# A change to a kernel

A Trainium2 kernel in raw Bass. Each change is traced through the code before it is run; then its result is given, and at the end why.

## The inputs

From the reference program:

~~~python
D_MODEL = 1024
BATCH = 1
SEQ = 256
DEPTH = 2
GRID_W = 64
CTX_LEN = 256
N_MIXERS = 2
HEAD_DIM = 64
N_HEADS = D_MODEL // HEAD_DIM
A_KV_HEADS = 4
A_GROUPS = N_HEADS // A_KV_HEADS
A_WINDOW = 128
A_BLOCK = 128
A_INNER = N_HEADS * HEAD_DIM
A_KV_DIM = A_KV_HEADS * HEAD_DIM
A_IN_DIM = 2 * A_INNER + 2 * A_KV_DIM
B_KH_MAX = 8
B_KW = 16
B_QW = 16
B_REG_W = 2 * B_KW
B_INNER = N_HEADS * HEAD_DIM
B_IN_DIM = 4 * B_INNER
ROPE_BASE = 10000.0
LN_EPS = 1e-5
NEG_INF = -1e30
DEEPNORM_ALPHA = (2.0 * DEPTH) ** 0.25
DEEPNORM_BETA = (8.0 * DEPTH) ** -0.25
N_LAYERS_A = (DEPTH + 1) // 2
N_LAYERS_B = DEPTH // 2
DEPTH_2 = 1
D_MIX = D_MODEL
D_ATTN = D_MIX // 2
N_HEADS_2 = D_ATTN // HEAD_DIM
D_CONV = D_MIX - D_ATTN
D_IN = 3 * D_ATTN + 2 * D_CONV
CONV_WIDTH = 31
DILATED_BRANCHES = ((128, 1), (512, 4), (2048, 16))
ATTN_BLOCK = 128
N_GROUPS = 4
EXPERTS_PER_GROUP = 8
N_EXPERTS = N_GROUPS * EXPERTS_PER_GROUP
TOP_K_INNER = 2
D_EXPERT = D_MODEL // 2
MOE_BLOCK = 256
def setup_inputs(seed=0):
    out = dict(first_inputs(seed))
    for name, value in second_inputs(seed + 1).items():
        if name != "x":
            out[name + "_2"] = value
    return out
def setup_inputs(seed=0):
    import zlib
    import numpy as np
    out = dict(_drawn_inputs(seed))
    spreads = {}
    factors = {'b_ada': 8.0,
     'a_sink': 8.0,
     'b_rel_bias': 4.073,
     'b_mod_2': 5.274,
     'g_norm1_2': 8.0,
     'conv_b_2': 6.868,
     'conv_ln_g_2': 8.0,
     'conv_ln_b_2': 8.0,
     'g_norm2_2': 4.923,
     'b_router_group_2': 8.0,
     'b_router_expert_2': 8.0}
    for name, (base, spread) in spreads.items():
        noise = np.random.default_rng([zlib.crc32(name.encode()), seed]).standard_normal(out[name].shape)
        drawn = base * np.exp(spread * noise) if base else spread * noise
        out[name] = __import__('jax').numpy.asarray(drawn.astype(out[name].dtype))
    for name, factor in factors.items():
        out[name] = (out[name] * factor).astype(out[name].dtype)
    return out
~~~

## The kernel

This version passes the check below. Parts that the changes do not touch are left out, as marked.

~~~python
from contextlib import ExitStack
import numpy as np
import concourse.bass as bass
from concourse import mybir
F32 = mybir.dt.float32
I32 = mybir.dt.int32
ACT = mybir.ActivationFunctionType
ALU = mybir.AluOpType
AX = mybir.AxisListType
P = 128
D = 1024
KT = D // P
S = 256
C = 256
T = S + C
NH = 16
HD = 64
KVH = 4
GRID_W = 64
KW = 16
REL_W, REL_H = 2 * KW - 1, 15
PADW = 2 * GRID_W - 1
BROWS = 6
# ... lines 24 to 35 left out
def const_layout():
    at, n = {}, 0
    for name, w in (("ident", P), ("fold", 3), ("eps", 2), ("mean", P), ("before", P), ("dist", 2 * S),
                    ("mult", 2 * S), ("col", GRID_W), ("slot", CAP), ("desc", NE),
# ... lines 40 to 43 left out
def constants():
    at, n = const_layout()
    out = np.zeros((P, n), np.float32)
    def put(name, a):
        out[:, at[name][0]:at[name][1]] = np.asarray(a, np.float32).reshape(a.shape[0], -1)
# ... lines 49 to 61 left out
    sub = np.arange(P) % HD
# ... lines 63 to 73 left out
    put("col", np.where((kc >= first) & (kc < first + KW), 0.0, -BIG)[:, ::-1])
    put("slot", np.tile(np.arange(CAP), (P, 1)))
    put("desc", np.tile(NE - np.arange(NE), (P, 1)))
    put("fold", np.arange(P)[:, None] % 32 == np.arange(3)[None, :])
# ... lines 78 to 86 left out
def chunk_plan():
    plan = []
    for stage, src, l, columns in (
            ("ada0", "w_ada", 0, range(4)), ("a_in", "a_w_in", 0, range(3)),
            ("ada0", "w_ada", 0, (4, 5)),
            ("a_in", "a_w_in", 0, (3, 4)),
            ("ada1", "w_ada", 1, range(4)), ("a_out", "a_w_out", 0, range(2)), ("ada1", "w_ada", 1, (4, 5)),
            ("b_in", "b_w_in", 0, range(8)),
            ("mod_a", "w_mod_2", 0, range(4)), ("b_out", "b_w_out", 0, range(2)), ("mod_a", "w_mod_2", 0, (4, 5)),
            ("c_in", "w_in_2", 0, (4, 3, 0, 1, 2)),
            ("mod_b", "w_mod_2", 0, range(6, 12)), ("c_out", "w_out_2", 0, range(2))):
        plan += [(stage, src, l, c) for c in columns]
# ... lines 99 to 132 left out
AHEAD = 3
def halves(un, n):
    return sum(-(-len(u[3]) // 2) for u in un[:n])
def build(nc, IN, consts_dram, relpad, out):
    CA, CN = const_layout()
    with ExitStack() as ctx:
        def sb(name, shape, dt=F32):
            return ctx.enter_context(nc.sbuf_tensor(name, shape, dt))
# ... lines 141 to 145 left out
        H = sb("H", [P, KT, T])
        U = sb("U", [P, KT * T])
        Q = sb("Q", [P, KT * T])
        G = sb("G", [P, KT * T])
        K = sb("K", [P, KT * T])
        prob = sb("prob", [P, AHEAD, 2 * T])
        probT = sb("probT", [P, 2 * T])
# ... lines 153 to 156 left out
        mod = sb("mod", [P, 2, 24, 2])
# ... lines 158 to 164 left out
        ps = ctx.enter_context(nc.psum_tensor("ps", [P, 8, 512], F32))
# ... lines 166 to 173 left out
        ident, meanm, before = cs("ident"), cs("mean"), cs("before")
        eps_ln, eps_rms = cs("eps")[:, 0:1], cs("eps")[:, 1:2]
        xrows = Q[:, :].rearrange("p (t f) -> p t f", t=4)
        vrows = K[:, 0:2 * P].rearrange("p (t f) -> p t f", t=2)
        crows = K[0:CONV_W, 512:512 + HID]
        uT = U[:, :].rearrange("p (j t) -> p j t", j=KT)
# ... lines 180 to 182 left out
        kTa = K[:, 0:1024].rearrange("p (j t) -> p j t", j=2)
        kSa = K[:, 1024:2048].rearrange("p (j t) -> p j t", j=2)
        va = K[:, 2048:3072].rearrange("p (t f) -> p t f", t=4)
        qTb = Q[:, 0:2048].rearrange("p (j t) -> p j t", j=KT)
        gTb = Q[:, 2048:4096].rearrange("p (j t) -> p j t", j=KT)
        kTb = K[:, :].rearrange("p (j t) -> p j t", j=KT)
        vb = G[:, :].rearrange("p (t f) -> p t f", t=4)
        sq = Q[:, :].rearrange("p (j t) -> p j t", j=KT)
        rstd = prob[:, 0, 0:512]
        mixT = U[:, 0:2048].rearrange("p (j t) -> p j t", j=KT)
        h1T = U[:, 2048:4096].rearrange("p (j t) -> p j t", j=KT)
        qTc = K[:, 0:1024].rearrange("p (j t) -> p j t", j=4)
        kTc = K[:, 1024:2048].rearrange("p (j t) -> p j t", j=4)
        vcr = K[:, 2048:3072].rearrange("p (t f) -> p t f", t=2)
        sigb = K[:, 3072:4096].rearrange("p (j t) -> p j t", j=4)
        GLU_W = CONV_W - 1 + S
        glu = G[:, 0:4 * GLU_W].rearrange("p (j t) -> p j t", j=4)
        convo = G[:, 2048:3072].rearrange("p (j t) -> p j t", j=4)
        csq = G[:, 3072:4096].rearrange("p (j t) -> p j t", j=4)
        sq2 = Q[:, 0:2048].rearrange("p (j t) -> p j t", j=KT)
        h2T = Q[:, 2048:4096].rearrange("p (j t) -> p j t", j=KT)
        yacc = U[:, 0:2048]
        h2rows = U[:, 2048:4096].rearrange("p (t f) -> p t f", t=2)
        pick = flat[:, 0:2 * P].rearrange("p (t s) -> p t s", t=2)
        wpick = flat[:, 2 * P:4 * P].rearrange("p (t s) -> p t s", t=2)
        wpickT = flat[:, 4 * P:6 * P]
        xg = prob[:, 0, :].rearrange("p (j s) -> p j s", j=KT)
# ... lines 210 to 216 stand in the diff
        rbias = flat[:, 9 * P:9 * P + 36]
        keysel = H[:, 0, S:S + 2 * NE].rearrange("p (t e) -> p t e", t=2)
        wsel = H[:, 1, S:S + 2 * NE].rearrange("p (t e) -> p t e", t=2)
        ones = H[:, 2, S:S + P]
        table_in = sem("table_in")
        cst_in, vec_in, sink_in = sem("cst_in"), sem("vec_in"), sem("sink_in")
        x_in, taps_in, taps_ok = [sem("x_in"), sem("ctx_in")], sem("taps_in"), sem("taps_ok")
        rel_in, rel_out, rel_zero = sem("rel_in"), sem("rel_out"), sem("rel_zero")
        full = [sem(f"full{i}") for i in range(SLOTS)]
        pe_vec, vec_ok = sem("pe_vec"), sem("vec_ok")
        pe_x, x_ok = sem("pe_x"), sem("x_ok")
        sil_ok = sem("sil_ok")
        st = {n: sem(n + "_done") for n in ("ada0", "a_in", "a_out", "ada1", "b_in", "b_out", "mod_a", "c_in",
                                            "c_out", "mod_b")}
        tk = {(n, e): sem(f"{n}_taken_{e}") for n in ("a_in", "b_in", "c_in") for e in ("act", "dve")}
        tk.update({(n, "dve"): sem(f"{n}_taken_dve") for n in ("a_out", "b_out", "c_out")})
        mod_ok, u_ok = sem("mod_ok"), sem("u_ok")
# ... lines 234 to 236 left out
        for L in "abc":
            for n in ("scores", "max", "exp", "prob", "turned", "copied", "pv", "o"):
                at[L, n] = sem(f"{L}_{n}")
# ... lines 240 to 254 left out
        row_ok, col_done = sem("row_ok"), sem("col_done")
        CHUNKS = {"ada0": 0, "ada1": 6, "mod_a": 12, "mod_b": 18}
# ... lines 257 to 262 left out
        UN = {L: units(L) for L in "abc"}
# ... lines 264 to 269 left out
        for s in ("ada0", "ada1", "mod_a", "mod_b"):
# ... lines 271 to 275 left out
        def chunk(n, c):
            second, first = isinstance(n, int) and n == 1, isinstance(n, int) and n == 0
            if second and c < SLOTS // 2:
                return (K, G, Q)[c][:, :].rearrange("p (k n) -> p k n", k=KT), extra_in, 16 * SLOTS // 2
# ... lines 280 to 284 left out
        def _(sp):
            def load_bias(heads):
                sp.wait_ge(rel_out, 16)
                sp.wait_ge(at["a", "max"], len(UN["a"]))
                for h in heads:
                    if h >= 4:
                        sp.wait_ge(bias_used, 2 * (h // 2 - 1))
                    for half in range(2):
                        first = (h * REL_H + BROWS - 1 - half) * PADW
                        src = bass.AP(relpad.tensor, first, [[1, GRID_W], [PADW, BROWS], [1, GRID_W]])
                        sp.dma_start(bias[half * 64:half * 64 + 64, h % 4].rearrange("p (r c) -> p r c", r=BROWS),
                                     src).then_inc(bias_in[h % 4], 16)
            CF = CA["mean"][0]
            sp.dma_start(cst[:, 0:CF], consts_dram[:, 0:CF]).then_inc(cst_in, 16)
            for n, (stage, src, l, c) in enumerate(PLAN):
                if n - SLOTS == PLACE["b_in"][2]:
                    load_bias(range(4))
                if n - SLOTS == PLACE["mod_a"][0]:
# ... lines 303 to 306 left out
                w = IN[src][l, :, c * COLS:(c + 1) * COLS].rearrange("(k p) n -> p k n", p=P)
# ... lines 308 to 331 left out
            def stream(n, pair):
                load_pair(n, pair * 2, lambda c: sp.wait_ge((gate_done, up_done, down_done)[c // 2], n))
            load_pair(2, 4, lambda c: sp.wait_ge(*((up_done, 1), (down_done, 1), (down_done, 1),
                                                   (up_done, 2), (down_done, 2), (down_done, 2))[c]))
            with sp.Fori(3, PAIRS) as pair:
                stream(pair, pair)
            sp.wait_ge(peak_ok, 1)
            most = sp.value_load(peak[:, :], min_val=0, max_val=S)
            with ExitStack() as passes:
                for r in range(1, PASSES):
                    passes.enter_context(sp.If(most > CAP * r))
                    with sp.Fori(0, PAIRS) as pair:
                        stream(r * PAIRS + pair, pair)
# ... lines 345 to 348 left out
        def _(pool):
# ... lines 350 to 362 left out
            def mask_bias(p):
                for h in (2 * p, 2 * p + 1):
                    pool.wait_ge(bias_in[h % 4], 32 * (h // 4 + 1))
                    tile = bias[:, h % 4].rearrange("p (r c) -> p r c", r=BROWS)
                    pool.tensor_tensor(tile, tile, cs("col").unsqueeze(1).broadcast_to([P, BROWS, GRID_W]),
# ... lines 368 to 376 left out
        def _(pe):
            mm, tr = nc.tensor.matmul, nc.tensor.transpose
# ... lines 379 to 397 left out
                    for t in range(2):
                        last = tr(ps[:, 1 + j % 4, t * P:(t + 1) * P], xrows[:, 2 * half + t, j * P:(j + 1) * P], ident)
                    last.then_inc(pe_x, 1)
            def stream(stage, c, bank):
                n = PLACE[stage][c]
                landed(n)
                for i in range(2):
                    for t in range(4):
                        k = 2 * t + i
                        last = mm(ps[32 * t:32 * t + 32, bank, :], sil[:, k, :], slot(n)[:, k, :],
                                  start=(i == 0), stop=(i == 1))
# ... lines 409 to 417 stand in the diff
                for c in chunks:
                    stream(stage, c, banks[c % 2])
                    if c != chunks[0]:
                        fold(stage, c - 1, v0, nv, to)
                fold(stage, chunks[-1], v0, nv, to)
            pe.wait_ge(sil_ok, 1)
            stream("ada0", 0, 5)
            turn_rows(0)
            stream("ada0", 1, 6)
            fold("ada0", 0, 0, 2, 7)
            turn_rows(1)
            turn_taps()
            stream("ada0", 2, 5)
            fold("ada0", 1, 0, 2, 7)
            stream("ada0", 3, 6)
            fold("ada0", 2, 0, 2, 7)
            fold("ada0", 3, 0, 2, 7)
            def in_proj(stage, src, widths, after=None):
                jobs = JOBS[stage]
                seen = -1
                for i, (kind, m, c, col, _) in enumerate(jobs):
# ... lines 439 to 446 left out
                    for k in range(KT):
# ... lines 448 to 450 left out
                        if kind == "v":
                            t = m[1] if stage == "b_in" else m
                            wid = 256 if stage == "a_in" else 512
                            last = mm(ps[:, b, 0:wid], src[:, k, t * P:(t + 1) * P], w[:, col:col + wid],
                                      start=(k == 0), stop=(k == KT - 1))
                        else:
                            wid = widths[kind]
                            last = mm(ps[:, b, 0:wid], w[:, col:col + P], src[:, k, 0:wid],
# ... lines 459 to 468 left out
            def beside(i):
                rotate(i)
                if i == 13:
                    pe.wait_ge(rope_ok, 10)
                    modulation("ada0", (4, 5), 0, 2, (5, 6), 4)
            def rotate(i):
                if 1 <= i <= 10:
                    r = i - 1
                    if r == 0:
                        pe.wait_ge(table_in, 32)
                    pe.wait_ge(tk["a_in", "act"], r + 1)
                    if r >= 2:
                        pe.wait_ge(rope_ok, r - 1)
                    src = qT[:, r, 0:S] if r < 8 else kTa[:, r - 8, 0:S]
                    mm(ps[:, 4 + r % 2, 0:S], rotm, src, start=True, stop=True).then_inc(rot_done, 1)
# ... lines 484 to 490 stand in the diff
                    if n >= 2:
                        pe.wait_ge(at[L, "exp"], n - 1)
                    for x in range(2):
                        h = 2 * p + x
# ... lines 495 to 502 stand in the diff
                        for x in range(2):
                            last = tr(ps[:, 4 + i // 2, (i % 2) * S + x * P:(i % 2) * S + (x + 1) * P],
                                      prob[:, n % AHEAD, x * T + i * P:x * T + (i + 1) * P], ident)
# ... lines 506 to 511 stand in the diff
                        if i % 2 == 0:
                            pe.wait_ge(at[L, "copied"], halves(un, n) + i // 2 + 1)
                        for x in range(2):
                            last = mm(ps[x * HD:(x + 1) * HD, 6 + n % 2, 0:P], v_of(2 * p + x, kt),
                                      probT[:, i * S + x * P:i * S + (x + 1) * P],
                                      start=(i == 0), stop=(i == len(kts) - 1))
                    last.then_inc(at[L, "pv"], 1)
            def half(h):
                return slice((h % 2) * HD, (h % 2) * HD + HD)
            def q_a(h, kind, qb):
                c0 = (0 if kind == "lat" else S) + qb * P
                return qT[half(h), h // 2, c0:c0 + P]
            def k_a(h, kts):
                kv = h // (NH // KVH)
                src = kTa if kv % 2 == h % 2 else kSa
                return src[half(h), kv // 2, kts[0] * P:(kts[-1] + 1) * P]
            def v_a(h, kt):
                kv = h // (NH // KVH)
                return va[:, kt, kv * HD:(kv + 1) * HD]
            pe.wait_ge(rope_ok, 10)
# ... lines 532 to 538 stand in the diff
                    if m % 4 == 0:
                        landed(n)
                    if m >= 4 and ks[0] == 0:
                        pe.wait_ge(tk[stage, "dve"], m - 3)
                    for k in ks:
                        last = mm(ps[:, m % 4, 0:width], slot(n)[:, k, (m % 4) * P:(m % 4 + 1) * P], src[:, k, 0:width],
                                  start=(k == 0), stop=(k == KT - 1))
                    if k == KT - 1:
                        last.then_inc(st[stage], 1)
                if late < KT:
                    for m in range(4):
                        part(m, range(late))
                    pe.wait_ge(nm["lnc", "out"], 4)
                    for m in range(4):
                        part(m, range(late, KT))
                for m in range(4 if late < KT else 0, KT):
                    part(m, range(KT))
            def feature_sum(bank, mat, src, n, width, ready, done):
                for j in range(n):
                    pe.wait_ge(ready, j + 1)
                    last = mm(ps[:, bank, 0:width], mat, src[:, j, 0:width], start=(j == 0), stop=(j == n - 1))
                last.then_inc(done, 1)
            def norm_stats(N, src, width, before, gates):
                feature_sum(4, meanm, H, KT, width, before, nm[N, "mean"])
                stage, v0, nv = gates
                for c in (4, 5):
                    stream(stage, c, (3, 6)[c % 2])
                feature_sum(5, meanm, src, KT, width, nm[N, "sq"], nm[N, "var"])
# ... lines 567 to 573 stand in the diff
            norm_stats("lna", sq, T, tk["a_out", "dve"], ("ada1", 0, 2))
            in_proj("b_in", uT, {"q": S, "k": T, "g": S})
            pe.wait_ge(tk["b_in", "dve"], sum(j[4] == "dve" for j in JOBS["b_in"]))
            pe.wait_ge(tk["b_in", "act"], sum(j[4] == "act" for j in JOBS["b_in"]))
# ... lines 578 to 586 stand in the diff
            norm_stats("lnb", sq, S, tk["b_out", "dve"], ("mod_a", 2, 1))
            feature_sum(4, meanm, sq2, KT, S, nm["rms1", "sq"], nm["rms1", "var"])
            in_proj("c_in", h1T, {"a": S, "b": S, "q": S, "k": S})
# ... lines 590 to 600 stand in the diff
            feature_sum(4, meanm, convo, 4, S, conv_ok, nm["lnc", "mean"])
            stream("mod_b", 4, 3)
            fold("mod_b", 3, 2, 1, 6)
            feature_sum(2, meanm, csq, 4, S, nm["lnc", "sq"], nm["lnc", "var"])
            stream("mod_b", 5, 5)
            fold("mod_b", 4, 2, 1, 6)
            fold("mod_b", 5, 2, 1, 6)
            pe.wait_ge(at["c", "o"], len(UN["c"]))
            pe.wait_ge(nm["lnc", "std"], 1)
            out_proj("c_out", mixT, S, late=4)
            feature_sum(4, meanm, sq2, KT, S, nm["rms2", "sq"], nm["rms2", "var"])
            pe.wait_ge(rt_in, 64)
            for t in range(2):
                for k in range(KT):
                    if t == 0:
                        pe.wait_ge(nm["rms2", "out"], k + 1)
                    last = mm(ps[:, 0, t * 64:t * 64 + 36], h2T[:, k, t * P:(t + 1) * P], wr[:, k, :],
# ... lines 618 to 627 left out
            mm(ps[:, 5, 0:NE], before, sel[:, 0, :], start=True, stop=True)
            mm(ps[:, 5, NE:2 * NE], ones, sel[:, 0, :], start=True, stop=False)
            mm(ps[:, 5, NE:2 * NE], before, sel[:, 1, :], start=False, stop=True)
            mm(ps[:, 5, 64:64 + NE], ones, sel[:, 0, :], start=True, stop=False)
            mm(ps[:, 5, 64:64 + NE], ones, sel[:, 1, :], start=False, stop=True).then_inc(ranks, 1)
            def gather(n):
                pe.wait_ge(pick_ok, n + 1)
                for j in range(KT):
                    for t in range(2):
                        last = mm(ps[:, j // 4, (j % 4) * P:(j % 4 + 1) * P], h2rows[:, t, j * P:(j + 1) * P],
# ... lines 638 to 640 left out
            def scatter(n):
                pe.wait_ge(wturn_ok, n + 1)
                for m in range(KT):
                    last = mm(ps[:, (7, 2, 3, 0)[m // 2], (m % 2) * S:(m % 2 + 1) * S], yrows[:, m * P:(m + 1) * P],
# ... lines 645 to 647 left out
            def experts(r, pair, first=False, final=False):
# ... lines 649 to 653 left out
                for i, done in enumerate((gate_done, up_done)):
                    for x in range(2):
                        pe.wait_ge(*chunk(n, 2 * i + x)[1:])
                    for k in range(KT):
                        for x in range(2):
                            last = mm(ps[x * CAP:(x + 1) * CAP, 2 + i, :], xg[:, k, x * CAP:(x + 1) * CAP],
# ... lines 660 to 682 left out
                for k in range(4):
                    for c in range(2):
                        for x in range(2):
                            last = mm(ps[x * CAP:(x + 1) * CAP, 5 + c, :], hidT[:, k, x * CAP:(x + 1) * CAP],
# ... lines 687 to 718 left out
        def _(act):
            a = nc.scalar.activation
            row = 0
            for name, n in VEC:
                src = IN[name]
                names = "a b" if len(src.shape) == 2 else "b"
                flat = src.rearrange("a b -> (a b)") if len(src.shape) == 2 else src
                r, t = row % P, row // P
                act.dma_start(vrows[r:r + n, t, :], flat.rearrange("(r f) -> r f", f=P)).then_inc(vec_in, 16)
                row += n
            act.dma_start(crows, IN["conv_w_2"][0]).then_inc(taps_in, 16)
            act.dma_start(sink[:, :], IN["a_sink"].broadcast_to([P, NH])).then_inc(sink_in, 16)
            act.wait_ge(cst_in, 16)
            act.wait_ge(vec_ok, 1)
            act.wait_ge(sil_zero, 1)
            a(sil[:, :, 0:3], vec[:, 0:3 * KT].rearrange("p (v k) -> p k v", v=3), ACT.Silu).then_inc(sil_ok, 1)
# ... lines 735 to 743 stand in the diff
                for i, (kind, m, _, _, eng) in enumerate(jobs):
                    if stage == "a_in" and i == 14:
                        mod_rows("ada0", (4, 5), (5, 6))
                    if eng == "act":
                        act.wait_ge(st[stage], i + 1)
                        how(kind, m, i % 4).then_inc(tk[stage, "act"], 1)
            def from_a(kind, m, b):
                if kind == "q":
                    return a(qT[:, m, :], ps[:, b, :], ACT.Copy, scale=HD ** -0.5)
                if kind == "k":
# ... lines 754 to 760 stand in the diff
                    act.wait_ge(at[L, "max"], n + 1)
                    if n >= AHEAD:
                        act.wait_ge(at[L, "turned"], n - AHEAD + 1)
                    s = soft[:, n % 4]
                    for x in range(2):
                        last = a(prob[:, n % AHEAD, x * T:x * T + w], ps[:, 2 * (n % 2) + x, 0:w], ACT.Exp,
                                 bias=s[:, 1, x:x + 1], accum_out=None if L == "c" else s[:, 2, x:x + 1])
                    for x in range(2 if L == "a" else 0):
                        h = 2 * un[n][0] + x
                        last = a(s[:, 3, x:x + 1], sink[:, h:h + 1], ACT.Exp, bias=s[:, 1, x:x + 1])
# ... lines 771 to 776 stand in the diff
                    if n >= 1:
                        act.wait_ge(at[L, "pv"], n)
                    for i in range(0, kts, 2):
                        w = min(2, kts - i) * S
# ... lines 781 to 788 stand in the diff
                    a(dst[:, j, 0:width], src[:, j, 0:width], ACT.Square).then_inc(nm[N, "sq"], 1)
            def root(N, bank, width, eps, scale=1.0):
                act.wait_ge(nm[N, "var"], 1)
                a(rstd[:, 0:width], ps[:, bank, 0:width], ACT.Sqrt, bias=eps, scale=scale).then_inc(nm[N, "std"], 1)
            def norm_stats(N, stage, width):
                squares(N, H, sq, KT, width, nm[N, "cent"])
                mod_rows(stage, (4, 5), (3, 6))
                root(N, 5, width, eps_ln)
            norm_stats("lna", "ada1", T)
            for j in range(KT):
                act.wait_ge(scaled, j + 1)
                a(uT[:, j, 0:S], H[:, j, 0:S], ACT.Identity, scale=mod[:, 1, 8 + j, 0:1], bias=mod[:, 1, j, 0:1])
                a(uT[:, j, S:T], H[:, j, S:T], ACT.Identity, scale=mod[:, 1, 8 + j, 1:2], bias=mod[:, 1, j, 1:2]
                  ).then_inc(u_ok, 1)
            def from_b(kind, m, b):
                if kind == "q":
                    return a(qTb[:, m, :], ps[:, b, 0:S], ACT.Copy, scale=HD ** -0.5)
                if kind == "k":
                    return a(kTb[:, m, :], ps[:, b, :], ACT.Copy)
                if kind == "v":
# ... lines 809 to 822 stand in the diff
            def rms_out(N, base, dst, gain_of, shift_of):
                for j in range(KT):
                    act.wait_ge(scaled, base + j + 1)
                    if shift_of:
                        ins = a(dst[:, j, 0:S], dst[:, j, 0:S], ACT.Identity, scale=gain_of(j), bias=shift_of(j))
                    else:
                        ins = a(dst[:, j, 0:S], dst[:, j, 0:S], ACT.Copy, scale=gain_of(j))
                    ins.then_inc(nm[N, "out"], 1)
            rms_out("rms1", KT, h1T, lambda j: gain[:, 0, j:j + 1], lambda j: mod2[:, j:j + 1])
            def from_c(kind, m, b):
                if kind == "b":
                    return a(sigb[:, m, :], ps[:, b, 0:S], ACT.Sigmoid)
                if kind == "q":
                    return a(qTc[:, m, :], ps[:, b, 0:S], ACT.Copy, scale=HD ** -0.5)
                if kind == "k":
# ... lines 838 to 845 stand in the diff
            root("lnc", 2, S, eps_rms, scale=float(D // HID))
            mod_rows("mod_b", (5,), (3, 5))
            for j in range(4):
                act.wait_ge(acc2_ok, j + 1)
                a(mixT[:, 4 + j, :], convo[:, j, :], ACT.Silu, scale=vc("conv_ln_g_2", j),
                  bias=vc("conv_ln_b_2", j)).then_inc(nm["lnc", "out"], 1)
            squares("rms2", H, sq2, KT, S, tk["c_out", "dve"])
            root("rms2", 4, S, eps_rms)
            rms_out("rms2", 2 * KT, h2T, lambda j: gain[:, 1, j:j + 1], lambda j: mod2[:, 24 + j:25 + j])
            def take_rows(b):
                act.wait_ge(h2r_turn, b + 1)
                dst = h2rows[:, b // 2, :].rearrange("q (j p) -> q j p", j=KT)[:, :, (b % 2) * 64:(b % 2 + 1) * 64]
                a(dst, ps[:, 1 + b, :].rearrange("q (p j) -> q j p", j=KT), ACT.Copy).then_inc(h2r_ok, 1)
# ... lines 859 to 866 left out
            def take_gather(n):
                act.wait_ge(gath, n * 2 + 1)
                a(xg[:, 0:4, :], ps[:, 0, :], ACT.Copy).then_inc(xg_act, 1)
            def experts(r, pair, final=False):
# ... lines 871 to 876 left out
                a(hidT[:, :, :], ps[:, 4, :], ACT.Copy).then_inc(hidT_ok, 1)
                act.wait_ge(wturn, n + 1)
                a(wpickT, ps[:, 4, 0:2 * P], ACT.Copy).then_inc(wturn_ok, 1)
                act.wait_ge(down_done, n + 1)
                a(yrows[:, 0:512], ps[:, 5, :], ACT.Copy).then_inc(yr_act, 1)
# ... lines 882 to 896 left out
            for b in range(0, 4, 2):
                act.wait_ge(oturn, b + 1)
                a(outrows[:, b // 2, 0:512], ps[:, b, :], ACT.Copy).then_inc(orow_ok, 1)
        @block.vector
        def _(dve):
# ... lines 902 to 924 left out
            def take_modulation(l):
                stage = f"ada{l}"
                dve.wait_ge(col_done, CHUNKS[stage] + 4)
                if l == 0:
                    dve.wait_ge(vec_ok, 1)
                step(take_columns(l, 0, 16))
                settle()
                v.tensor_scalar(mod[:, l, 8:16, :], mod[:, l, 8:16, :], 1.0, None, ALU.add).then_inc(mod_ok, 1)
                dve.wait_ge(mod_ok, 2 * l + 1)
            def take_gates(l):
                dve.wait_ge(col_done, CHUNKS[f"ada{l}"] + 6)
                step(take_columns(l, 16, 24))
# ... lines 937 to 945 stand in the diff
                    step(v.tensor_scalar(uT[:, j, 0:S], H[:, j, 0:S], mod[:, l, 8 + j, 0:1], mod[:, l, j, 0:1],
                                         ALU.mult, ALU.add))
                    v.tensor_scalar(uT[:, j, S:T], H[:, j, S:T], mod[:, l, 8 + j, 1:2], mod[:, l, j, 1:2],
                                    ALU.mult, ALU.add).then_inc(u_ok, 1)
            take_modulation(0)
            dve.wait_ge(x_ok, 2 * KT)
            modulate(0)
            tmp = probT[:, 0:512].rearrange("p (a t) -> p a t", a=2)
            dve.wait_ge(table_in, 32)
            dve.wait_ge(rel_out, 16)
            def rope(r):
# ... lines 957 to 975 left out
            def attention(L, prepare):
                un = UN[L]
                def row_max(n):
                    p, kind, qb, kts = un[n]
                    dve.wait_ge(at[L, "scores"], n + 1)
# ... lines 981 to 983 left out
                    if L == "a":
                        step(v.tensor_reduce(s[:, 0, :], sc, AX.X, ALU.max, negate=True))
                        settle()
                        v.tensor_tensor(s[:, 1, :], s[:, 0, :], negsink[:, 2 * p:2 * p + 2], ALU.min
                                        ).then_inc(at[L, "max"], 1)
                    else:
                        v.tensor_reduce(s[:, 1, :], sc, AX.X, ALU.max, negate=True).then_inc(at[L, "max"], 1)
                def sums(n):
                    w = len(un[n][3]) * P
                    s = soft[:, n % 4]
                    dve.wait_ge(at[L, "exp"], n + 1)
                    if L == "a":
                        step(v.tensor_tensor(s[:, 2, :], s[:, 2, :], s[:, 3, :], ALU.add))
                        settle()
                    if L == "c":
                        qb = un[n][2]
                        mult = cs("mult")[:, qb * S:qb * S + w]
                        for x in range(2):
                            pr = prob[:, n % AHEAD, x * T:x * T + w]
# ... lines 1003 to 1007 left out
                    for x in range(2):
                        pr = prob[:, n % AHEAD, x * T:x * T + w]
                        last = v.tensor_scalar(pr, pr, s[:, 4, x:x + 1], None, ALU.mult)
                    last.then_inc(at[L, "prob"], 1)
                def take_out(n):
                    p, kind, qb, _ = un[n]
                    dve.wait_ge(at[L, "pv"], n + 1)
                    src = ps[:, 6 + n % 2, 0:P]
                    c0 = (0 if kind == "lat" else S) + qb * P
                    if L == "a":
                        o = v.tensor_tensor(oT[:, p, c0:c0 + P], src, gT[:, p, c0:c0 + P], ALU.mult)
                    elif L == "b":
                        o = v.tensor_tensor(oT[:, p, c0:c0 + P], src, gTb[:, p, c0:c0 + P], ALU.mult)
                    else:
                        o = v.tensor_copy(mixT[:, p, c0:c0 + P], src)
                    o.then_inc(at[L, "o"], 1)
# ... lines 1024 to 1063 left out
            attention("a", mask_a)
            def residual(stage, l, parts):
                dve.wait_ge(mod_ok, 2 * l + 2)
                for m in range(KT):
# ... lines 1068 to 1070 left out
                    for i, (c0, c1) in enumerate(parts):
                        ins = v.scalar_tensor_tensor(H[:, m, c0:c1], ps[:, m % 4, c0:c1], mod[:, l, 16 + m, i:i + 1],
                                                     H[:, m, c0:c1], ALU.mult, ALU.add)
# ... lines 1074 to 1086 left out
            def scale_all(dst, src, w):
                for j in range(KT):
                    v.tensor_tensor(dst[:, j, 0:w], src[:, j, 0:w], rstd[:, 0:w], ALU.mult).then_inc(scaled, 1)
            take_modulation(1)
            part = probT[:, 0:16].rearrange("p (j c) -> p j c", c=2)
            g0, b0 = (vec[:, VAT[x]:VAT[x] + KT] for x in ("ln_g", "ln_b"))
            step(v.tensor_tensor(part, mod[:, 1, 8:16, :], b0.unsqueeze(2).broadcast_to([P, KT, 2]), ALU.mult))
            settle()
            step(v.tensor_tensor(mod[:, 1, 0:8, :], mod[:, 1, 0:8, :], part, ALU.add))
            step(v.tensor_tensor(mod[:, 1, 8:16, :], mod[:, 1, 8:16, :], g0.unsqueeze(2).broadcast_to([P, KT, 2]),
                                 ALU.mult))
            settle()
            residual("a_out", 0, ((0, S), (S, T)))
            center("lna", T)
            dve.wait_ge(nm["lna", "sq"], KT)
            scale_all(H, H, T)
# ... lines 1103 to 1108 left out
            jobs = JOBS["b_in"]
            for i, (kind, m, _, _, eng) in enumerate(jobs):
                if eng == "dve":
                    dve.wait_ge(st["b_in"], i + 1)
                    dst = kTb[:, m, :] if kind == "k" else vb[:, m[1], m[0] * 512:(m[0] + 1) * 512]
                    v.tensor_copy(dst, ps[:, i % 4, :]).then_inc(tk["b_in", "dve"], 1)
            attention("b", bias_b)
            def take_mod2(chunk, col, m0, m1, bank):
                dve.wait_ge(col_done, chunk)
                return v.tensor_tensor(mod2[:, m0:m1], ps[:, bank, col:col + m1 - m0],
                                       vec[:, VAT["b_mod_2"] + m0:VAT["b_mod_2"] + m1], ALU.add).then_inc(mod_ok, 1)
            def gains(i, name, col):
# ... lines 1121 to 1127 stand in the diff
            center("lnb", S)
            dve.wait_ge(nm["lnb", "sq"], KT)
            for j in range(KT + 1):
                if j < KT:
                    step(v.tensor_tensor(H[:, j, 0:S], H[:, j, 0:S], rstd[:, 0:S], ALU.mult))
                if j >= 1:
                    dve.wait_ge(dve_step, steps[0] - (j < KT))
                    i = j - 1
                    v.tensor_scalar(H[:, i, 0:S], H[:, i, 0:S], vc("ln_g", 8 + i), vc("ln_b", 8 + i),
                                    ALU.mult, ALU.add).then_inc(nm["lnb", "out"], 1)
            take_mod2(CHUNKS["mod_a"] + 6, 16, 16, 24, 7)
            dve.wait_ge(nm["lnb", "out"], KT)
# ... lines 1140 to 1146 left out
                                ).then_inc(tk["c_in", "dve"], 1)
            dve.wait_ge(tk["c_in", "dve"], 4)
            base = steps[0]
            for j in range(4):
                step(v.tensor_scalar(convo[:, j, :], glu[:, j, 0:S], conv_taps[:, j, 0:1], vc("conv_b_2", j),
                                     ALU.mult, ALU.add))
            for k in range(1, CONV_W):
                for j in range(4):
                    dve.wait_ge(dve_step, base + 4 * (k - 1) + j + 1)
                    ins = v.scalar_tensor_tensor(convo[:, j, :], glu[:, j, k:k + S], conv_taps[:, j, k:k + 1],
                                                 convo[:, j, :], ALU.mult, ALU.add)
                    if k < CONV_W - 1:
# ... lines 1159 to 1166 stand in the diff
            dve.wait_ge(conv_ok, 4)
            for j in range(4):
                v.tensor_tensor(convo[:, j, :], convo[:, j, :], probT[:, 0:S], ALU.subtract
                                ).then_inc(nm["lnc", "cent"], 1)
            dve.wait_ge(nm["lnc", "std"], 1)
            step(v.reciprocal(rstd[:, 0:S], rstd[:, 0:S]))
# ... lines 1173 to 1180 stand in the diff
                v.scalar_tensor_tensor(H[:, m, 0:S], ps[:, m % 4, 0:S], mod2[:, 16 + m:17 + m], H[:, m, 0:S],
                                       ALU.mult, ALU.add).then_inc(tk["c_out", "dve"], 1)
            dve.wait_ge(tk["c_out", "dve"], KT)
            invert("rms2", S)
            scale_all(h2T, H, S)
            def rr(i):
                return route[:, i, :].rearrange("p (t e) -> p t e", t=2)
            def r8(i):
                return route[:, i, 0:8].rearrange("p (t g) -> p t g", t=2)
            def r2(i, a=0):
                return route[:, i, a:a + 2]
            def bc(x, n):
# ... lines 1193 to 1311 left out
def kernel(**inputs):
# ... lines 1313 to 1318 left out
    for name in _INS:
        a = _np.ascontiguousarray(inputs[name])
        arrays[f"in_{name}"] = a
        aps[name] = nc.dram_tensor(f"in_{name}", a.shape, _mybir.dt.from_np(a.dtype), kind="ExternalInput").ap()
    arrays["in_consts"] = constants()
    consts = nc.dram_tensor("in_consts", arrays["in_consts"].shape, _mybir.dt.float32, kind="ExternalInput").ap()
    relpad = nc.dram_tensor("relpad", (NH * REL_H, PADW), _mybir.dt.float32, kind="Internal").ap()
# ... lines 1326 to 1329 left out
~~~

## The check

Each version is built for the chip and then run in the instruction-level simulator with its race detector on. The run must end, and the outputs must be finite and agree with the reference within bounds. A version can fail by a data race, a semaphore race, a deadlock, NaN or inf, wrong values, a read of memory that it has not written, or a refusal by the build. The simulator fills memory that was never written with NaN and refuses most reads of bytes that still belong to an earlier tile.

## Change 1, to the kernel above

~~~diff
--- before.py
+++ after.py
@@ -210,7 +210,15 @@
         yrows = probT[:, :]
         hidT = prob[:, 1, 0:512].rearrange("p (k s) -> p k s", k=4)
         sgl, hid = prob[:, 2, 0:512], prob[:, 2, 512:1024]
-        modrow = prob[:, 1, :].rearrange("p (b n) -> p b n", b=2)
+        EARLY = {"ada1": 2, "mod_a": 2, "mod_b": 3}
+        rows_after = prob[:, 1, :].rearrange("p (b n) -> p b n", b=2)
+        rows_beside = {"ada1": K[:, 3072:4096].rearrange("p (b n) -> p b n", b=2),
+                       "mod_a": U[:, :].rearrange("p (b i t) -> p b i t", b=4, i=2)[:, 0:2, :, S:T],
+                       "mod_b": U[:, 2048:3584].rearrange("p (b n) -> p b n", b=3)}
+        def modrow(stage, c):
+            if c < EARLY.get(stage, 0):
+                return rows_beside[stage][:, c]
+            return rows_after[:, c % 2, :]
         route = probT[:, :].rearrange("p (r n) -> p r n", n=2 * 32)
         outrows = Q[:, 0:2048].rearrange("p (t f) -> p t f", t=2)
         wr = flat[:, 6 * P:6 * P + KT * 36].rearrange("p (j n) -> p j n", j=KT)
@@ -409,9 +417,11 @@
                 last.then_inc(st[stage], 1)
             def fold(stage, c, v0, nv, bank):
                 pe.wait_ge(row_ok, CHUNKS[stage] + c + 1)
+                row = modrow(stage, c)
                 for m in range(4):
-                    col = (4 * c + m) * nv
-                    last = mm(ps[:, bank, col:col + nv], modrow[:, c % 2, m * P:(m + 1) * P],
+                    col = (S if stage != "ada0" and c < 4 else 0) + (4 * c + m) * nv
+                    part = row[:, m // 2, (m % 2) * P:(m % 2 + 1) * P] if len(row.shape) == 3 else row[:, m * P:(m + 1) * P]
+                    last = mm(ps[:, bank, col:col + nv], part,
                               cs("fold")[:, v0:v0 + nv], start=True, stop=True)
                 last.then_inc(col_done, 1)
             def modulation(stage, chunks, v0, nv, banks, to):
@@ -484,7 +494,7 @@
             pe.wait_ge(taps_ok, 1)
             in_proj("a_in", uT, {"q": T, "k": T, "g": T}, beside)
             pe.wait_ge(mod_ok, 2)
-            def attention(L, q_of, k_of, v_of):
+            def attention(L, q_of, k_of, v_of, stage, v0, nv):
                 un = UN[L]
                 def scores(n):
                     p, kind, qb, kts = un[n]
@@ -495,8 +505,11 @@
                         last = mm(ps[:, 2 * (n % 2) + x, 0:len(kts) * P], q_of(h, kind, qb), k_of(h, kts),
                                   start=True, stop=True)
                     last.then_inc(at[L, "scores"], 1)
-                for n in range(AHEAD):
+                for n in range(2):
                     scores(n)
+                for c in range(EARLY[stage]):
+                    stream(stage, c, (6, 7, 5)[c])
+                scores(2)
                 for n, (p, kind, qb, kts) in enumerate(un):
                     pe.wait_ge(at[L, "prob"], n + 1)
                     for i in range(len(kts)):
@@ -506,6 +519,9 @@
                     last.then_inc(at[L, "turned"], 1)
                     if n + AHEAD < len(un):
                         scores(n + AHEAD)
+                    if n == 0:
+                        for c in range(EARLY[stage]):
+                            fold(stage, c, v0, nv, 6)
                     if n >= 2:
                         pe.wait_ge(at[L, "o"], n - 1)
                     for i, kt in enumerate(kts):
@@ -532,7 +548,7 @@
             pe.wait_ge(swap_ok, 2)
             pe.wait_ge(tk["a_in", "dve"], 4)
             pe.wait_ge(tk["a_in", "act"], 18)
-            attention("a", q_a, k_a, v_a)
+            attention("a", q_a, k_a, v_a, "ada1", 0, 2)
             def out_proj(stage, src, width, late=KT):
                 def part(m, ks):
                     n = PLACE[stage][m // 4]
@@ -567,7 +583,7 @@
                 for c in (4, 5):
                     fold(stage, c, v0, nv, 7)
             pe.wait_ge(at["a", "o"], len(UN["a"]) - 1)
-            modulation("ada1", range(4), 0, 2, (4, 5), 6)
+            modulation("ada1", range(2, 4), 0, 2, (4, 5), 6)
             pe.wait_ge(at["a", "o"], len(UN["a"]))
             out_proj("a_out", oT, T)
             pe.wait_ge(mod_ok, 3)
@@ -578,9 +594,9 @@
             pe.wait_ge(mod_ok, 4)
             attention("b", lambda h, kind, qb: qTb[half(h), h // 2, qb * P:(qb + 1) * P],
                       lambda h, kts: kTb[half(h), h // 2, 0:len(kts) * P],
-                      lambda h, kt: vb[:, kt, h * HD:(h + 1) * HD])
+                      lambda h, kt: vb[:, kt, h * HD:(h + 1) * HD], "mod_a", 2, 1)
             pe.wait_ge(at["b", "o"], len(UN["b"]) - 1)
-            modulation("mod_a", range(4), 2, 1, (4, 5), 6)
+            modulation("mod_a", range(2, 4), 2, 1, (4, 5), 6)
             pe.wait_ge(at["b", "o"], len(UN["b"]))
             out_proj("b_out", oT, S)
             pe.wait_ge(mod_ok, 5)
@@ -590,11 +606,9 @@
             pe.wait_ge(tk["c_in", "act"], sum(j[4] == "act" for j in JOBS["c_in"]))
             pe.wait_ge(tk["c_in", "dve"], 4)
             pe.wait_ge(mod_ok, 6)
-            modulation("mod_b", range(3), 2, 1, (5, 6), 7)
-            pe.wait_ge(mod_ok, 7)
             attention("c", lambda h, kind, qb: qTc[half(h), h // 2, qb * P:(qb + 1) * P],
                       lambda h, kts: kTc[half(h), h // 2, 0:len(kts) * P],
-                      lambda h, kt: vcr[:, kt, h * HD:(h + 1) * HD])
+                      lambda h, kt: vcr[:, kt, h * HD:(h + 1) * HD], "mod_b", 2, 1)
             pe.wait_ge(at["c", "o"], len(UN["c"]) - 1)
             stream("mod_b", 3, 5)
             pe.wait_ge(conv_ok, 4)
@@ -735,9 +749,13 @@
             def mod_rows(stage, chunks, banks):
                 for c in chunks:
                     act.wait_ge(st[stage], c + 1)
-                    if c >= 2:
+                    if c >= 2 + EARLY.get(stage, 0):
                         act.wait_ge(col_done, CHUNKS[stage] + c - 1)
-                    a(modrow[:, c % 2, :], ps[:, banks[c % 2], :], ACT.Copy).then_inc(row_ok, 1)
+                    row = modrow(stage, c)
+                    src = ps[:, banks[c % len(banks)], :]
+                    if len(row.shape) == 3:
+                        src = src.rearrange("p (i t) -> p i t", i=2)
+                    a(row, src, ACT.Copy).then_inc(row_ok, 1)
             mod_rows("ada0", range(4), (5, 6))
             def evac_in(stage, how):
                 jobs = JOBS[stage]
@@ -754,7 +772,7 @@
                     return a(kTa[:, m, :], ps[:, b, :], ACT.Copy)
                 return a(gT[:, m, :], ps[:, b, :], ACT.Silu)
             evac_in("a_in", from_a)
-            def attention(L):
+            def attention(L, stage):
                 un = UN[L]
                 def exps(n):
                     w = len(un[n][3]) * P
@@ -771,6 +789,7 @@
                     last.then_inc(at[L, "exp"], 1)
                 exps(0)
                 exps(1)
+                mod_rows(stage, range(EARLY[stage]), (6, 7, 5))
                 for n in range(len(un)):
                     kts = len(un[n][3])
                     act.wait_ge(at[L, "turned"], n + 1)
@@ -781,8 +800,8 @@
                         a(probT[:, i * S:i * S + w], ps[:, 4 + i // 2, 0:w], ACT.Copy).then_inc(at[L, "copied"], 1)
                     if n + 2 < len(un):
                         exps(n + 2)
-            attention("a")
-            mod_rows("ada1", range(4), (4, 5))
+            attention("a", "ada1")
+            mod_rows("ada1", range(2, 4), (4, 5))
             def squares(N, src, dst, n, width, ready, base=0):
                 for j in range(n):
                     act.wait_ge(ready, base + j + 1)
@@ -809,14 +828,14 @@
                     return a(vb[:, m[1], m[0] * 512:(m[0] + 1) * 512], ps[:, b, :], ACT.Copy)
                 return a(gTb[:, m, :], ps[:, b, 0:S], ACT.Silu)
             evac_in("b_in", from_b)
-            attention("b")
+            attention("b", "mod_a")
             act.dma_start(wr[:, :, 0:NG], IN["w_router_group_2"][0].rearrange("(k p) n -> p k n", p=P)
                           ).then_inc(rt_in, 16)
             act.dma_start(wr[:, :, NG:NG + NE], IN["w_router_expert_2"][0].rearrange("(k p) n -> p k n", p=P)
                           ).then_inc(rt_in, 16)
             act.dma_start(rbias[:, 0:NG], IN["b_router_group_2"].broadcast_to([P, NG])).then_inc(rt_in, 16)
             act.dma_start(rbias[:, NG:NG + NE], IN["b_router_expert_2"].broadcast_to([P, NE])).then_inc(rt_in, 16)
-            mod_rows("mod_a", range(4), (4, 5))
+            mod_rows("mod_a", range(2, 4), (4, 5))
             norm_stats("lnb", "mod_a", S)
             squares("rms1", H, sq2, KT, S, nm["lnb", "out"])
             root("rms1", 4, S, eps_rms)
@@ -838,8 +857,7 @@
                     return a(kTc[:, m, :], ps[:, b, 0:S], ACT.Copy)
                 return a(vcr[:, m, :], ps[:, b, :], ACT.Copy)
             evac_in("c_in", from_c)
-            mod_rows("mod_b", range(3), (5, 6))
-            attention("c")
+            attention("c", "mod_b")
             mod_rows("mod_b", (3,), (3, 5))
             squares("lnc", convo, csq, 4, S, nm["lnc", "cent"])
             mod_rows("mod_b", (4,), (3, 5))
@@ -937,9 +955,9 @@
                 settle()
                 v.tensor_scalar(mod[:, l, 16:24, :], mod[:, l, 16:24, :], 1.0 / ALPHA, None, ALU.mult).then_inc(mod_ok, 1)
             def take_columns(l, c0, c1):
-                bank = (7, 4)[c0 > 0] if l == 0 else (6, 7)[c0 > 0]
+                bank, off = ((7, 4)[c0 > 0], 0) if l == 0 else ((6, 7)[c0 > 0], S if c0 == 0 else 0)
                 b = vec[:, VAT["b_ada"] + 24 * l + c0:VAT["b_ada"] + 24 * l + c1]
-                return v.tensor_tensor(mod[:, l, c0:c1], ps[:, bank, 2 * c0:2 * c1].rearrange("p (m c) -> p m c", c=2),
+                return v.tensor_tensor(mod[:, l, c0:c1], ps[:, bank, off + 2 * c0:off + 2 * c1].rearrange("p (m c) -> p m c", c=2),
                                        b.unsqueeze(2).broadcast_to([P, c1 - c0, 2]), ALU.add)
             def modulate(l):
                 for j in range(KT):
@@ -1121,7 +1139,7 @@
                 step(v.scalar_tensor_tensor(gain[:, i, :], mod2[:, col:col + KT], 1.0,
                                             vec[:, VAT[name]:VAT[name] + KT], ALU.add, ALU.mult))
                 settle()
-            take_mod2(CHUNKS["mod_a"] + 4, 0, 0, 16, 6)
+            take_mod2(CHUNKS["mod_a"] + 4, S, 0, 16, 6)
             dve.wait_ge(mod_ok, 5)
             gains(0, "g_norm1_2", 8)
             residual("b_out", 1, ((0, S),))
@@ -1159,8 +1177,8 @@
                         step(ins)
                     else:
                         ins.then_inc(conv_ok, 1)
-            take_mod2(CHUNKS["mod_b"] + 3, 0, 24, 36, 7)
             attention("c", bias_c)
+            take_mod2(CHUNKS["mod_b"] + 3, S, 24, 36, 6)
             dve.wait_ge(nm["lnc", "mean"], 1)
             step(v.tensor_scalar(probT[:, 0:S], ps[:, 4, 0:S], float(D // HID), None, ALU.mult))
             settle()
@@ -1173,8 +1191,9 @@
             settle()
             for j in range(4):
                 v.tensor_tensor(convo[:, j, :], convo[:, j, :], rstd[:, 0:S], ALU.mult).then_inc(acc2_ok, 1)
-            take_mod2(CHUNKS["mod_b"] + 6, 12, 36, 48, 6)
-            dve.wait_ge(mod_ok, 8)
+            take_mod2(CHUNKS["mod_b"] + 4, S + 12, 36, 40, 6)
+            take_mod2(CHUNKS["mod_b"] + 6, 16, 40, 48, 6)
+            dve.wait_ge(mod_ok, 9)
             gains(1, "g_norm2_2", 32)
             for m in range(KT):
                 dve.wait_ge(st["c_out"], m + 1)
~~~

### Trace

1. Hunks in order.
- Views: `modrow` becomes a function. Early chunks (ada1 0-1, mod_a 0-1, mod_b 0-2) go to `K[:,3072:4096]`, to U columns S:T of tiles 0-3, and to `U[:,2048:3584]`. Later chunks go to `prob[:,1,:]`.
- PE `fold`: column offset S for chunks below 4 of every stage except ada0; handles a 3-D row.
- PE `attention`: two `scores`, then `stream` into banks 6, 7, 5, then `scores(2)`. Folds into bank 6 at n == 0.
- PE callers: `modulation` over `range(2,4)`; the mod_b modulation and `wait_ge(mod_ok, 7)` before attention c are removed.
- ACT `mod_rows`: `col_done` wait only for c >= 2+EARLY; bank index `c % len(banks)`; early rows are copied after `exps(1)`.
- DVE: `take_columns` and `take_mod2` read at offset S; the mod_b take moves after attention c and reads bank 6; the last take is split in two; `mod_ok` 8 becomes 9.

2. PE order at the start of attention L: scores(0) to banks 0,1; scores(1) to banks 2,3; streams; scores(2) waits `exp >= 1`. ACT runs exps(0), exps(1), then mod_rows, which waits `st[stage] >= c+1`. The streams need only `landed(n)`. For ada1, the chunks follow a_in (3,4) in PLAN, so their slots are freed by a_in work that is already finished. Lines 303-306 and `landed` are left out. exps(0) and exps(1) need `max` 1 and 2, which come from scores 0 and 1. No cycle forms here.

3. Is bank 6 protected between the stream, the ACT copy and the fold? The stream of c=0 writes all 512 columns of bank 6. `fold(c=0)` waits `row_ok >= CHUNKS+1`, which the copy of bank 6 increments. The later folds wait +2 and +3. The PV matmul for n=0 writes `ps[.., 6, 0:P]` after all the folds. PV for n=1 writes bank 7 after the wait on row 1. These are ordered.

4. Bank 5 for mod_b chunk 2. The transposes write `ps[:, 4 + i // 2]` at n=0 before the fold's wait on `row_ok`. They are guarded only by `at[c,"prob"] >= 1`, which follows exps(0), not mod_rows. In layer c the keys are `kTc` with S=256 columns, so there are at most 2 key tiles and i // 2 = 0. Only bank 4 is written. Layers a and b use banks 6 and 7 only for early chunks. This closes.

5. Do the fold results survive in bank 6? The columns are ada1 256..287, mod_a 256..271, and mod_b 256..267 then 268..271 for c=3. PV writes only columns 0:128. The Trainium skill, "PSUM — Partial Sum Buffer", states that a starting matmul clears written-bits and not data, so the folded columns stay. Each fold is start-and-stop and runs before the PV group opens. `take_out` reads bank 6 only after `pv`, so the folds at n=0 precede any DVE read.

6. Earlier readers of banks 6, 7, 5 before the early streams.
- Layer a: `mod_ok >= 2` follows take_gates(0), which follows `col_done` 6 and so the ACT copies of banks 5 and 6. Bank 7 was read by take_modulation(0) at `mod_ok` 1.
- Layer b: `mod_ok >= 4` covers take_gates(1) on bank 7. The copy of ada1 chunk 5 from bank 6 precedes fold 5.
- Layer c: `mod_ok >= 6` covers `take_mod2(mod_a+6, ..., 7)`. Root lnb on bank 5 precedes ACT's c_in evacuation, which PE waits on.

7. The beside rows.
- ada1: K 3072:4096 lies beyond `va` (2048:3072) and is free until kTb. The b_in evacuation comes after the folds.
- mod_a: U columns S:T. In layer b `take_out` writes oT at `qb*P` for latent queries. The definition of oT is left out. uT's readers (b_in) finished before the stream that gates the copy.
- mod_b: U 2048:3584 is h1T, consumed by c_in, and mixT is 0:2048. The 3-D `part` for m=0..3 picks [0,0:128], [0,128:256], [1,0:128], [1,128:256], which matches the copy's `(i t)` split.

8. Late rows in `prob[:,1,:]`.
- ada1 and mod_a: c=2,3 copy without a `col_done` wait (threshold 4). They write halves 0 and 1, whose last readers were the transposes, and ACT waited on `turned`. c=4 waits `col_done` +3 (fold 2) and c=5 waits +4. Correct.
- mod_b: the threshold is 5. c=3 writes half 1. c=4 writes half 0 with no wait; no earlier mod_b chunk used half 0. c=5 waits `col_done >= 18+4`, which is fold 3, the reader of half 1. Correct.

9. `modulation(stage, range(2,4), ..., (4,5), 6)`: stream 2 to bank 4, stream 3 to bank 5, fold 2, fold 3. ACT reads `banks[c % 2]`, which matches. The folds write bank 6 after `o >= len-1`. The last unit n=len-1 uses bank 6+n%2. The unit count comes from head pairs times query blocks and is even, so that bank is 7. `units` is left out. The fold bank and this wait are unchanged.

10. Bank 6 at the tail of layer c. DVE runs `take_mod2(21, S, 24, 36, 6)` right after its attention c, reading columns 256:268. PE later runs `fold("mod_b", 3, 2, 1, 6)`, writing 268:272 of the same bank. Is that fold ordered after the read? The fold waits `row_ok >= 22`, the ACT copy of stream 3, with no DVE link. Before it PE waits `o >= len-1` and `conv_ok >= 4`, both incremented by DVE before the take. The removed `pe.wait_ge(mod_ok, 7)` held PE behind that take, which then read bank 7. Nothing printed orders this PE write against the DVE read.

11. Timing of that pair. The take can issue as soon as the last `take_out` is done. Fold 3 needs stream 3, the mean sum, stream 4 and an ACT copy. They probably do not overlap in time, but they are unordered.

12. The split take. `take_mod2(22, S+12, 36, 40, 6)` reads 268:272 after `col_done` 22. Folds 4 and 5 write columns 16:24 of bank 6. DVE reaches this take only after `lnc std`, which follows the var sum. PE then runs stream 5, fold 4 and fold 5, waiting only on `landed(n)` and `row_ok`. Fold 5 needs `row_ok` 24, which ACT gives after root lnc. DVE does the reciprocal and four multiplies after that same root. So the DVE read of bank 6 and fold 5's write run close together with no order. The earlier single take waited `col_done` 24. The Trainium skill, "PSUM — Partial Sum Buffer", states that two engines on one bank and quadrant collide even at disjoint columns.

13. Indices and counts. mod2 36:40 comes from chunk 3 at 268..271, and 40:48 from columns 16..23. `mod_ok` reaches 7, 8, 9, which matches the wait on 9. Values are right and no wait is left unsatisfied.

14. Weighing. No deadlock, unwritten read or index fault was found. Two unordered pairs remain, both a PE write and a DVE read in bank 6 at disjoint columns: fold 3 against the take of 256:268, then folds 4 and 5 against the take of 268:272. The bytes differ, so the fault is a bank conflict rather than an overlap. The forecast is a PSUM bank conflict at the tail of layer c.

Verdict before the run: it fails with a data race (chance of passing: 35 in 100).

### Result

The version failed with a data race.

~~~text
PsumBankConflict: PSUM bank conflict (core 0): PE WRITE(ps) and the earlier DVE READ(ps) both use PSUM bank 6, partitions 0-31, and nothing orders them: the earlier instruction is DVE instruction #730 and engine PE is only synchronized with DVE instructions through #728.
Prior Instruction I-6766 : DVE TensorTensor wait:S[col_done]>=21 out=[dt.float32@mod2_set+24:[[48, 128], [1, 12]]] in=[dt.float32@ps_set+3328:[[4096, 128], [1, 12]], dt.float32@vec_set+152:[[188, 128], [1, 12]]] op=AluOpType.add  update:S[mod_ok]++1
Current Instruction I-2805 :  PE Matmult wait:S[row_ok]>=22 out=[dt.float32@ps_set+3340:[[4096, 128], [1, 1]]] in=[dt.float32@cst_set+130:[[1573, 128], [1, 1]], dt.float32@prob_set+1536:[[3072, 128], [1, 128]]] start_tensor_calc=True stop_tensor_calc=True tile_size=(128, 128) tile_position=(0, 0) 
~~~

## Trying a fix

Step 10 found this pair: DVE #730 is the take of `ps_set+3328` (columns 256:268), and the PE `Matmult` at 3340 is fold 3, both in bank 6; PE knows DVE only through #728. Step 12's take of 268:272 needs the same cure.

~~~diff
--- before.py
+++ after.py
@@ -615,4 +615,5 @@
             feature_sum(4, meanm, convo, 4, S, conv_ok, nm["lnc", "mean"])
             stream("mod_b", 4, 3)
+            pe.wait_ge(mod_ok, 7)
             fold("mod_b", 3, 2, 1, 6)
             feature_sum(2, meanm, csq, 4, S, nm["lnc", "sq"], nm["lnc", "var"])
@@ -1192,5 +1193,5 @@
             for j in range(4):
                 v.tensor_tensor(convo[:, j, :], convo[:, j, :], rstd[:, 0:S], ALU.mult).then_inc(acc2_ok, 1)
-            take_mod2(CHUNKS["mod_b"] + 4, S + 12, 36, 40, 6)
+            take_mod2(CHUNKS["mod_b"] + 6, S + 12, 36, 40, 6)
             take_mod2(CHUNKS["mod_b"] + 6, 16, 40, 48, 6)
             dve.wait_ge(mod_ok, 9)
~~~

Fold 3 now follows the first take, whose `mod_ok` is the seventh. That take needs only `col_done` 21 and the end of attention c, so no cycle forms. The take of 268:272 now waits for `col_done` 24, after folds 4 and 5, as the single take did. Increments 8 and 9 come after the PE wait, so the count stays sound. A fault in left-out lines that this one hid remains the main risk. Chance of passing: 87 in 100.

The patched version passed the check.

The run passed and confirms that the two hunks together close the reported pair and show no further fault; the patched version was not run on a chip. The wait on `mod_ok` 7 cures that pair. The hunk for 268:272 was not tested alone, so it is not proven necessary. It gives up reading those columns at `col_done` 22, before folds 4 and 5; the early chunks beside attention stay.

## Why change 1 failed

The rule is that the accesses of two engines to one PSUM bank, in the same quadrant of 32 partitions, must be ordered. The Trainium skill, "PSUM — Partial Sum Buffer", states that overlapping accesses collide even at disjoint columns, raise an error and mostly give readers wrong data. A chip run goes wrong when they overlap in time. Before the change this take read bank 7, and `pe.wait_ge(mod_ok, 7)` held PE behind it.

The trace in hindsight. Step 10 decided it, and it holds: it named the read of columns 256:268, the write at 268 by fold 3, and the lost wait on `mod_ok` 7. The doubt in step 11, whether the two overlap in time, did not matter, since the simulator objects to the missing order, at disjoint columns too, as step 14 forecast. The second pair, of step 12, was never reported by a run; it is absent from the patched version, whose take waits for `col_done` 24. Step 5 says that each fold runs before the PV group opens. That is false for the folds of the later chunks, chunk 3 of mod_b among them, which run after the PV groups of bank 6 have closed; their results are safe all the same. Step 2 rested on the left-out `landed`, step 7 on the unprinted `oT`, and steps 4 and 9 on the unprinted `units`; the patched version keeps those lines and runs clean in the simulator.

To carry over. When a PSUM read is moved into a bank that PE writes later, check that the PE write is ordered after the read, directly or through other engines, even where the columns are disjoint. When a take is split so that one part waits on a lower count, check which writes to that bank can still follow.
